# A change to a kernel

A Trainium2 kernel in Tile. Each change is traced through the code before it is run; then its result is given, and at the end why.

## The inputs

From the reference program:

~~~python
D_MODEL = 1024
BATCH = 1
SEQ = 512
DEPTH = 1
MIX_WIDTH = D_MODEL
RET_HEADS = 4
RET_DK = MIX_WIDTH // (2 * RET_HEADS)
RET_DV = MIX_WIDTH // (2 * RET_HEADS)
RET_WIDTH = RET_HEADS * RET_DV
RET_CHUNK = 128
DIFF_HEADS = 4
DIFF_DQK = MIX_WIDTH // (4 * DIFF_HEADS)
DIFF_DV = 2 * DIFF_DQK
DIFF_WIDTH = DIFF_HEADS * DIFF_DV
Q_BLOCK = 128
IN_SPLITS = [RET_HEADS * RET_DK, RET_HEADS * RET_DK, RET_WIDTH, RET_WIDTH,
             DIFF_HEADS * 2 * DIFF_DQK, DIFF_HEADS * 2 * DIFF_DQK, DIFF_WIDTH]
IN_COLS = sum(IN_SPLITS)
IN_OFFSETS = [int(o) for o in np.cumsum(IN_SPLITS)[:-1]]
PEER_HEADS = 8
PEER_TOPK = 16
N_KEYS = 128
N_EXPERTS = N_KEYS * N_KEYS
PEER_DQ = 256
PEER_TOKEN_BLOCK = 128
RMS_EPS = 1e-6
NEG_INF = -1e30
CHUNK = 64
EPS = 1e-6
N_HEADS_A = 8
N_KV_A = 2
HEAD_DIM = 64
ROT_DIM = HEAD_DIM // 4
ROPE_THETA = 500000.0
N_IDX_HEADS = 8
IDX_DIM = 32
IDX_ROT_DIM = IDX_DIM // 4
TOPK_MAX = 256
WIDTH_A = N_HEADS_A * HEAD_DIM
N_POOL_GROUPS = 4
def setup_inputs(seed=0):
    out = dict(first_inputs(seed))
    for name, value in second_inputs(seed + 1).items():
        if name != "x":
            out[name + "_2"] = value
    return out
def setup_inputs(seed=0):
    import zlib
    import numpy as np
    out = dict(_drawn_inputs(seed))
    spreads = {}
    factors = {'diff_lambda': 6.481,
     'diff_subln_g': 3.642,
     'norm_ffn_g': 3.312,
     'norm_g_2': 5.734,
     'merge_bias_2': 8.0,
     'q_norm_g_2': 8.0,
     'k_norm_g_2': 8.0}
    for name, (base, spread) in spreads.items():
        noise = np.random.default_rng([zlib.crc32(name.encode()), seed]).standard_normal(out[name].shape)
        drawn = base * np.exp(spread * noise) if base else spread * noise
        out[name] = __import__('jax').numpy.asarray(drawn.astype(out[name].dtype))
    for name, factor in factors.items():
        out[name] = (out[name] * factor).astype(out[name].dtype)
    return out
~~~

## The kernel

This version passes the check below. Parts that the changes do not touch are left out, as marked.

~~~python
from contextlib import ExitStack
import numpy as np
import concourse.bass as bass
import concourse.tile as tile
from concourse import mybir
F32 = mybir.dt.float32
F32R = mybir.dt.float32r
BF16 = mybir.dt.bfloat16
F16 = mybir.dt.float16
I32 = mybir.dt.int32
U32 = mybir.dt.uint32
AF = mybir.ActivationFunctionType
OP = mybir.AluOpType
AX = mybir.AxisListType
P = 128
D = 1024
T = 512
NT = T // P
EPS = 1e-6
NEG = -1e30
GONE = -3e38
TWO_PI = 2.0 * np.pi
LI = 0.8 - 0.6 * float(np.exp(-0.0))
def shape_constants():
# ... lines 25 to 36 left out
    parts["row"] = np.tile(np.arange(float(P)), (P, 1))
    half = r // 64
    parts["blk"] = np.where(half[None, :] <= half[:, None], 0.0, NEG)
    parts["iota"] = np.tile(np.arange(16.0), (P, 1))
    fa = np.float32(500000.0) ** (-np.arange(8, dtype=np.float32) / np.float32(8))
    fi = np.float32(500000.0) ** (-np.arange(4, dtype=np.float32) / np.float32(4))
    parts["freq"] = np.tile(np.concatenate([fa, fi]).astype(np.float32), (P, 1))
    cnt = np.stack([1.0 / np.minimum(np.arange(16) + 1, w) for w in (2, 4, 8, 16)])
    parts["icnt"] = np.tile(cnt.reshape(1, -1), (P, 1))
    at, out = {}, []
    n = 0
    for k, v in parts.items():
        v = np.asarray(v, np.float32)
        at[k] = (n, v.shape[1])
        n += v.shape[1]
        out.append(v)
    return np.ascontiguousarray(np.concatenate(out, axis=1)), at
def bcast_rows(ap, n):
    return bass.AP(tensor=ap.tensor, offset=ap.offset, ap=[[0, P], [1, n]])
class Net:
    def __init__(self, tc, ctx, a, const_at, dbg=None):
# ... lines 58 to 61 left out
        pool = lambda name, bufs=1, **k: ctx.enter_context(tc.tile_pool(name=name, bufs=bufs, **k))
# ... lines 63 to 66 left out
        self.ident = self.const(self.keep, "ident")
        self.xs, self.ei, self.gw, self.s = {}, {}, {}, {}
        self.xd = [self.dram.tile([P, D], F32, name=f"xd{t}") for t in range(NT)]
        self.xnd = {t: self.dram.tile([P, D], F32, name=f"xnd{t}") for t in GATHER}
        self.half = self.keep.tile([P, 16], F32, name="half")
        nc.gpsimd.memset(self.half, -0.5)
        self.picks, self.act = {}, {}
        self.turn = 0
        self.whole = True
        self.last = None
    def behind(self):
        return self.tc.issue_after(self.last.ins) if self.last else ExitStack()
    def load(self, pool, ts, src):
        for t in ts:
            xt = pool.tile([P, D], F32, name=f"x{t % 3}")
            self.nc.sync.dma_start(xt, src(t))
            self.xs[t] = xt
    def const(self, pool, name, **k):
        o, n = self.const_at[name]
        t = pool.tile([P, n], F32, name="c_" + name, **k)
        self.nc.sync.dma_start(t, self.a["consts"][:, o:o + n])
        return t
    def row(self, pool, ap, n, name, **k):
        t = pool.tile([P, n], F32, name=name, **k)
        self.nc.sync.dma_start(t, bcast_rows(ap, n))
        return t
    def show(self, name, ap, idx=None):
        if name in self.dbg:
            o = self.a["dbg_" + name]
            self.nc.sync.dma_start(o if idx is None else o[idx], ap)
    def acc(self):
        return self.ps.tile([P, 512], F32, name="acc", bufs=4)
    def sc(self):
        return self.ps.tile([P, 512], F32, name="sc", bufs=2)
    def sa(self, i):
        return self.acc() if i % 2 else self.sc()
    def tr(self):
        return self.ps.tile([P, 4, P], F32, name="tr", bufs=2)
    def split(self, hi, lo, src, eng=None):
        self.nc.scalar.activation(hi, src, AF.Copy)
        (eng or self.nc.vector).tensor_tensor(lo, src, hi.bitcast(F32), OP.subtract)
    def rstd(self, ss, n, width):
        nc = self.nc
        ms = self.wk.tile([P, 16], F32, name="ms", bufs=3)
        nc.vector.tensor_scalar(ms[:, :n], ss, 1.0 / width, EPS, op0=OP.mult, op1=OP.add)
        r = self.wk.tile([P, 16], F32, name="rstd", bufs=3)
        self.root = nc.gpsimd.tensor_tensor(r[:, :n], ms[:, :n], self.half[:, :n], OP.pow)
        return r
    def norm(self, out, x, g, scratch=None):
        nc = self.nc
        ss = self.wk.tile([P, 1], F32, name="ss", bufs=3)
        nc.scalar.activation(out if scratch is None else scratch, x, AF.Square, accum_out=ss)
        r = self.rstd(ss, 1, D)
        nc.vector.scalar_tensor_tensor(out, x, r[:, :1], g, op0=OP.mult, op1=OP.mult)
    def tsplit(self, hl, src, k0, i, bank=None, whole=None):
        nc = self.nc
        for j in range(0, src.shape[1] // P, 4):
# ... lines 124 to 127 left out
            if len(hl) == 1:
                nc.scalar.activation(hl[0][at], p, AF.Copy)
            else:
                self.split(hl[0][at], hl[1][at], p)
            if whole is not None:
                nc.scalar.activation(whole[:, j:j + 4, :], p, AF.Copy)
    def pair(self, n):
        if n == 1 and self.whole:
            if self.lone:
                return self.tp.tile([P, 8, P], F32, name="Tone"),
            return self.tp.tile([P, 8, P], F32, name="Thi", padded_shape=[P, 8, self.tpn * P]),
        hi = self.tp.tile([P, 8, n * P], F32R, name="Thi", padded_shape=[P, 8, self.tpn * P])
        lo = self.tp.tile([P, 8, n * P], F32R, name="Tlo", padded_shape=[P, 8, self.tpn * P])
        return hi, lo
    def weights(self, w, c0, n, nk, whole=False):
        nc = self.nc
        v = lambda b: b[:, :2 * n].rearrange("p (a n) -> p a n", a=2)
        for kk in range(0, nk, 2):
            self.turn += 1
            if whole and self.turn % 3:
                raw = v(self.ws.tile([P, D], F32R, name=("whi", "wlo")[self.turn % 3 - 1], bufs=3)).bitcast(F32)
            else:
                raw = v(self.wr.tile([P, D], F32, name="raw", bufs=self.nraw))
            self.loaded = nc.sync.dma_start(raw, w[kk * P:(kk + 2) * P, c0:c0 + n].rearrange("(a p) n -> p a n", p=P))
            parts = [raw]
            if not whole:
                parts = [v(self.ws.tile([P, D], F32R, name=x, bufs=3)) for x in ("whi", "wlo")]
                self.split(*parts, raw, nc.gpsimd if self.turn % self.lo_of[1] < self.lo_of[0] else None)
            for i in range(2):
                yield kk + i, [x[:, i, :] for x in parts]
    @staticmethod
    def passes(x, w):
        if len(x) == 1:
            return [(x[0], w[0])]
        return [(x[0], w[0]), (x[0], w[1]), (x[1], w[0])]
    def proj(self, hl, w, c0, n, nk, ntile, evac, k0=0):
        ps = [self.acc() for _ in range(ntile)]
        for k, parts in self.weights(w, c0, n, nk, len(hl) == 1):
            for i in range(ntile):
                ws = self.passes([x[:, k0 + k, i * P:(i + 1) * P] for x in hl], parts)
                for q, (x, y) in enumerate(ws):
                    self.nc.tensor.matmul(ps[i][:, :n], x, y, start=k == 0 and q == 0,
                                          stop=k == nk - 1 and q == len(ws) - 1)
        for i in range(ntile):
            evac(i, ps[i][:, :n])
    def projT(self, hl, w, c0, ntile, dst, scales, pool):
        nc = self.nc
        ncol = ntile * P
        if ntile == 1 and len(hl) == 2:
            def evac(i, p):
                t = pool.tile([P, 512], F32, name="once", bufs=OB, padded_shape=[P, 640])
                nc.scalar.activation(t, p, AF.Copy)
                q = self.tr()
                for c in range(4):
                    nc.tensor.transpose(q[:, c, :], t[:, c * P:(c + 1) * P], self.ident)
                if len(set(scales)) == 1:
                    nc.scalar.activation(dst, q, AF.Copy, scale=scales[0])
                else:
                    for c in range(4):
                        nc.scalar.activation(dst[:, c, :], q[:, c, :], AF.Copy, scale=scales[c])
            self.proj(hl, w, c0, 512, 8, 1, evac)
            return
        ps = [self.acc() for _ in range(4)]
        for k, parts in self.weights(w, c0, 512, 8, len(hl) == 1):
            for c in range(4):
                ws = self.passes([x[:, c * P:(c + 1) * P] for x in parts], [x[:, k, :] for x in hl])
                for q, (x, y) in enumerate(ws):
                    nc.tensor.matmul(ps[c][:, :ncol], x, y, start=k == 0 and q == 0, stop=k == 7 and q == len(ws) - 1)
        for c in range(4):
            nc.scalar.activation(dst[:, c, :], ps[c][:, :ncol], AF.Copy, scale=scales[c])
    def mixer_setup(self, pool):
        nc, a = self.nc, self.a
        self.b1 = pool
        self.rkT = pool.tile([P, 4, T], F32, name="rkT")
        self.dkT = pool.tile([P, 4, T], F32, name="dkT")
        self.rv = pool.tile([P, NT, 512], F32, name="rv")
        self.dv = pool.tile([P, NT, 512], F32, name="dv")
# ... lines 205 to 207 left out
        lam = pool.tile([P, 4], F32, name="lam")
        with self.tc.tile_pool(name="lp", bufs=1) as lpp:
            lp = self.row(lpp, a["diff_lambda"], 256, "lp")
            scr = lpp.tile([P, 64], F32, name="scr")
# ... lines 212 to 220 left out
    def masks(self):
        self.rmask, self.abias = self.const(self.b1, "ret"), self.const(self.b1, "ali")
    def mixer(self, ts):
# ... lines 224 to 229 left out
        hl = self.pair(n)
# ... lines 231 to 233 left out
        for i, t in enumerate(ts):
            h = self.hn.tile([P, D], F32, name="h")
            self.norm(h, self.xs[t], g)
            self.tsplit(hl, h, 0, i)
        if t0 == 0:
            self.masks()
        with tc.tile_pool(name="mq", bufs=1) as mq, tc.tile_pool(name="mw", bufs=2) as mw:
            dqT = mq.tile([P, 4, n * P], F32, name="dqT")
            mix = mq.tile([P, n, D], F32, name="mixed")
            def put(dst, i0=0, f=AF.Copy):
                return lambda i, p: nc.scalar.activation(dst[:, i0 + i, :], p, f)
            if t0:
                self.lo_of = LO2F
            self.projT(hl, w, 2560, n, self.dkT[:, :, cols], [1.0] * 4, self.hn)
            self.lead = self.loaded
            if t0 and LO2N == 1:
                self.lo_of = LO2
            self.proj(hl, w, 3072, 512, 8, n, put(self.dv, t0))
            if t0 and LO2N == 2:
                self.lo_of = LO2
            self.projT(hl, w, 2048, n, dqT, [64 ** -0.5 / s for s in slopes], mw)
            if MARK == 1: self.last = self.last or self.loaded
            soft, heads = {}, {}
            def front(i, t, h):
                w_ = (t + 1) * P
                pe = []
                sm = mw.tile([P, 2], F32, name="sm", bufs=DEEP + 2)
# ... lines 261 to 265 left out
                r = mw.tile([P, 3], F32, name="rc", bufs=DEEP + 2)
# ... lines 267 to 270 left out
            def back(i, t, h):
                if h == 0:
                    heads[0] = mw.tile([P, 512], F32, name="heads", bufs=1)
                e, r = soft.pop((i, h))
                aT = self.transposed(mw, e, t + 1)
                o = self.tr()[:, 0, :]
                for j in range(t + 1):
                    nc.tensor.matmul(o, aT[:, j, :], self.dv[:, j, h * P:(h + 1) * P], start=j == 0, stop=j == t)
                nc.scalar.activation(heads[0][:, h * P:(h + 1) * P], o, AF.Copy, scale=r)
                if h == 3:
                    self.headnorm(heads[0], lambda h: self.gs, mix[:, i, 512:1024])
# ... lines 282 to 284 left out
            qT = mq.tile([P, 4, n * P], F32, name="rqT")
            sg = mq.tile([P, n, 512], F32, name="sg")
# ... lines 287 to 294 left out
            for i, t in enumerate(ts):
# ... lines 296 to 298 left out
                for h in range(4):
                    s = self.sa(h)
                    for j in range(t + 1):
                        nc.tensor.matmul(s[:, j * P:(j + 1) * P], self.rkT[:, h, j * P:(j + 1) * P], qT[:, h, qs],
                                         start=True, stop=True)
                    pt = mw.tile([P, w_], F32, name="PT", padded_shape=[P, T])
# ... lines 305 to 311 left out
            for c in (0, 512):
                def add(i, p):
                    x = self.xs[ts[i]][:, c:c + 512]
                    nc.vector.tensor_tensor(x, p, x, OP.add)
                self.proj(hl, self.a["w_out"][0], c, 512, 8, n, add)
            for t in ts:
                self.show("x1", self.xs[t], slice(t * P, (t + 1) * P))
    def expo(self, pool, s, bias, n, sm, name, scale=1.0, bufs=2):
        nc = self.nc
        e = pool.tile([P, n], F32, name=name, padded_shape=[P, T], bufs=bufs)
        mx = pool.tile([P, 1], F32, name="mx", bufs=4)
        nc.vector.tensor_tensor_reduce(e, s, bias, -scale, -GONE, OP.add, OP.min, accum_out=mx)
        nc.scalar.activation(e, e, AF.Exp, bias=mx, scale=-1.0, accum_out=sm)
        return e
    def transposed(self, pool, src, n):
        nc = self.nc
        p = self.tr()
        for j in range(n):
            nc.tensor.transpose(p[:, j, :], src[:, j * P:(j + 1) * P], self.ident)
        t = pool.tile([P, n, P], F32, name="aT", padded_shape=[P, 4, P])
        nc.scalar.activation(t, p[:, :n, :], AF.Copy)
        return t
    def headnorm(self, o, scale, dst):
        nc = self.nc
        ss = self.wk.tile([P, 4], F32, name="hss", bufs=3)
        for h in range(4):
            s = slice(h * P, (h + 1) * P)
            nc.scalar.activation(dst[:, s], o[:, s], AF.Square, accum_out=ss[:, h:h + 1])
        r = self.rstd(ss, 4, P)
        for h in range(4):
            s = slice(h * P, (h + 1) * P)
            nc.vector.scalar_tensor_tensor(dst[:, s], o[:, s], r[:, h:h + 1], scale(h), op0=OP.mult, op1=OP.mult)
    def top16(self, lists):
        nc = self.nc
        for r in (slice(0, 8), slice(8, 16)):
            for v, ix, src in lists:
                nc.vector.max(v[:, r], src)
            for v, ix, src in lists:
                nc.vector.max_index(ix[:, r], v[:, r], src)
            if r.start == 0:
                for v, ix, src in lists:
                    nc.vector.match_replace(src, v[:, r], src, GONE)
    def select_setup(self, pool):
        nc = self.nc
        iota = self.const(pool, "iota")
        self.iota = self.keep.tile([P, 16], BF16, name="iotab")
        nc.vector.tensor_copy(self.iota, iota)
        self.skT = pool.tile([P, 16, P], F32, name="skT")
        for j in range(0, 16, 4):
            sk = self.skT[:, j:j + 4, :]
            with self.tc.issue_after(self.lead.ins):
                nc.sync.dma_start(sk, self.a["peer_subkeys"][0, j // 2:j // 2 + 2].rearrange("h p k d -> k (h p) d"))
            p = self.tr()
# ... lines 365 to 367 left out
    def scores(self, ts, sp, sw):
        nc, a, tc = self.nc, self.a, self.tc
        n = len(ts)
        hl = self.pair(n)
        with self.behind():
            g = self.row(sw, a["norm_ffn_g"], D, "grow", bufs=1)
        for i, t in enumerate(ts):
            xn = sw.tile([P, D], F32, name="xnt")
            self.norm(xn, self.xs[t], g)
            o = DENSE.index(t) * P if t in DENSE else None
            self.tsplit(hl, xn, 0, i, whole=None if o is None else self.xw[:, :, o:o + P])
            if t in GATHER:
                nc.sync.dma_start(self.xnd[t], xn)
            nc.sync.dma_start(self.xd[t], self.xs[t])
        self.normed = self.root.ins
        for t in ts:
            st = sp.tile([P, 16, P], F32, name=f"s{t}", bufs=1)
            self.s[t] = st
        for b in range(4):
            qT = sw.tile([P, 4, n * P], F32, name="pqT")
            self.projT(hl, a["peer_wq"][0], b * 512, n, qT, [1.0] * 4, sw)
            for i, t in enumerate(ts):
# ... lines 390 to 393 left out
                nc.scalar.activation(self.s[t][:, 4 * b:4 * b + 4, :].rearrange("p a b -> p (a b)"), p, AF.Copy)
        return hl
    def select(self, t, sw, idx, parts=1):
        nc = self.nc
        n = 8 // parts
        flat = lambda x: x.rearrange("p a b -> p (a b)")
        dense = t not in GATHER
        eng = [nc.gpsimd if t and c in SPOOL else nc.vector for c in "abcdefgh"]
        if not dense:
            ei, gws = self.picks[t]
            self.ei[t], self.gw[t] = ei, flat(gws)
        for part in range(parts):
            h0 = part * n
            full, f3 = [P, n, 16, 16], [P, n, 16]
            v = sw.tile([P, n, 2, 16], F32, name="v")
            ix = sw.tile([P, n, 2, 16], U32, name="ix")
            self.top16([(v[:, h, q, :], ix[:, h, q, :], self.s[t][:, 2 * (h0 + h) + q, :])
                        for h in range(n) for q in range(2)])
            cand = sw.tile([P, n, 136], F32, name="cand", bufs=1)
# ... lines 413 to 417 left out
            cv = sw.tile(f3, F32, name="cv")
            ci = sw.tile(f3, U32, name="ci")
            self.top16([(cv[:, h, :], ci[:, h, :], cand[:, h]) for h in range(n)])
            ixb = sw.tile([P, n, 2, 16], BF16, name="ixb", bufs=1)
            eng[2].tensor_copy(ixb, ix)
            cu = sw.tile([P, 3, n, 16], U32, name="cu", bufs=1)
# ... lines 424 to 426 left out
            cf = sw.tile([P, 3, n, 16], F32, name="cf", bufs=1)
            nc.vector.tensor_copy(cf, cu)
            ab = sw.tile([P, 2, n, 16], BF16, name="ab", bufs=1)
            d = sw.tile(f3, F32, name="d", bufs=1)
# ... lines 431 to 434 left out
            fnd = sw.tile([P, 3, n, 16], F32, name="fnd", bufs=2)
            for q in range(2):
                oh = sw.tile(full, BF16, name="oh", bufs=1)
# ... lines 438 to 442 left out
                nc.vector.tensor_tensor(fnd[:, q], oh[:, :, :, 0], oh[:, :, :, 1], OP.add)
            gw = fnd[:, 2] if dense else gws[:, h0:h0 + n]
            sm = sw.tile([P, n], F32, name="gsm")
            eng[7].tensor_tensor(gw, cv, cv[:, :, 0:1].to_broadcast(f3), OP.subtract)
# ... lines 447 to 450 left out
            if not dense:
                nc.vector.scalar_tensor_tensor(ei[:, h0 * 16:(h0 + n) * 16], flat(fnd[:, 0]), 128.0, flat(fnd[:, 1]),
                                               op0=OP.mult, op1=OP.add)
        if dense:
            self.show("gw", flat(gw), slice(t * P, (t + 1) * P))
            p = self.wide()
            for j in range(3):
                self.picked = nc.tensor.transpose(p[:, j, :], flat(fnd[:, j]), self.ident).ins
            o = DENSE.index(t) * P
            nc.scalar.activation(idx[:, 0:2, o:o + P], p[:, 0:2, :], AF.Copy)
            nc.scalar.activation(self.gk[:, o:o + P], p[:, 2, :], AF.Copy)
    def room(self, t, pool):
        self.picks[t] = pool.tile([P, P], I32, name=f"ei{t}"), pool.tile([P, 8, 16], F32, name=f"gw{t}")
        self.act[t] = pool.tile([P, P], F32, name=f"act{t}")
    def gather(self, t, hold):
        nc, a = self.nc, self.a
        ei, gw = self.ei[t], self.gw[t]
        act = self.act[t]
        pause = self.normed if t == 0 else None
        xn = self.ga.tile([P, D], F32, name="gx", bufs=1)
        nc.sync.dma_start(xn, self.xnd[t])
        for k in range(P):
            r = self.fetch(a["peer_u"][0], ei, k, self.mark if k >= hold else pause if k >= PAUSE else None)
            nc.vector.scalar_tensor_tensor(r, r, 1.0, xn, op0=OP.mult, op1=OP.mult, accum_out=act[:, k:k + 1])
        nc.scalar.activation(act, act, AF.Gelu)
        nc.vector.tensor_tensor(act, act, gw, OP.mult)
        x = self.ga.tile([P, D], F32, name="gx", bufs=1)
        nc.sync.dma_start(x, self.xd[t])
        for k in range(P):
            r = self.fetch(a["peer_v"][0], ei, k, self.mark if P + k >= hold else pause)
            nc.vector.scalar_tensor_tensor(x, r, act[:, k:k + 1], x, op0=OP.mult, op1=OP.add)
        if t == GATHER[-1]:
            self.xs = {t: x}
        else:
            nc.sync.dma_start(self.xd[t], x)
    def fetch(self, src, ei, k, hold):
        r = self.ga.tile([P, D], F32, name="rows", bufs=ROWS)
        with self.tc.issue_after(hold) if hold else ExitStack():
            self.nc.gpsimd.indirect_dma_start(out=r, out_offset=None, in_=src,
                                              in_offset=bass.IndirectOffsetOnAxis(ap=ei[:, k:k + 1], axis=0))
        return r
    def spread(self, idx, sa, sb, gb):
        nc = self.nc
        full = [P, P, 4]
        cr = gb.tile([P, 4, P], F32, name="A", bufs=AB)[:, 0, :]
        o, _ = self.const_at["row"]
        nc.sync.dma_start(cr, self.a["consts"][:, o:o + P])
        row4 = gb.tile(full, F16, name="row4", bufs=1)
        nc.scalar.activation(row4, cr[:, :, None].to_broadcast(full), AF.Copy)
        for t in range(0, sa.shape[2], 4):
            p = self.acc()
            E1 = gb.tile(full, F16, name="E1", bufs=AB)
            E2 = gb.tile([P, 4, P], F32, name="E2", bufs=AB)
            A = gb.tile([P, 4, P], F32, name="A", bufs=AB)
            nc.vector.tensor_tensor(E1, row4, idx[:, 0, None, t:t + 4].to_broadcast(full), OP.is_equal)
            nc.vector.tensor_tensor(E2, row4.rearrange("p a t -> p t a"),
                                    idx[:, 1, t:t + 4, None].to_broadcast(E2.shape), OP.is_equal)
            for i in range(4):
                nc.scalar.activation(A[:, i, :], E1[:, :, i], AF.Copy, scale=self.gk[:, t + i:t + i + 1])
            for i in range(4):
                nc.tensor.matmul(p[:, i * P:(i + 1) * P], E2[:, i, :], A[:, i, :], start=True, stop=True)
            g = p.rearrange("p (t a) -> p a t", t=4)
            d = sa[:, 0:EARLY, t:t + 4]
            nc.vector.tensor_tensor(d, g[:, 0:EARLY, :], d, OP.mult)
            nc.vector.tensor_copy(sa[:, EARLY:, t:t + 4], g[:, EARLY:SA, :])
            if t % 8:
                nc.vector.tensor_copy(sb[:, :, t:t + 4], g[:, SA:, :])
            else:
                nc.scalar.activation(sb[:, :, t:t + 4], g[:, SA:, :], AF.Copy)
            if t == HOLD:
                self.sb_last = sb[:, 0, t:t + 1]
                self.hold(gb)
    def wide(self):
        return self.ps.tile([P, 4, P], F32, name="acc", bufs=4)
    def up(self, e, hl, nt, dst, pool, half, bank=None):
        nc = self.nc
        u = self.st.tile([P, D], F32, name="raw", bufs=RAW)
        self.lastu = nc.sync.dma_start(u, self.a["peer_u"][0, e * P:(e + 1) * P, :])
        h = self.sc()
        for f in range(2):
            uT = [pool.tile([P, 4, P], x.dtype, name="uT", bufs=half) for x in hl]
            self.tsplit(uT, u[:, f * 512:(f + 1) * 512], 0, 0, bank)
            for k in range(4):
                ps = self.passes([x[:, k, :] for x in uT], [x[:, 4 * f + k, 0:nt] for x in hl])
                for q, (x, y) in enumerate(ps):
                    nc.tensor.matmul(h[:, :nt], x, y, start=f == k == q == 0, stop=f == 1 and k == 3 and q == len(ps) - 1)
        nc.scalar.activation(dst, h[:, :nt], AF.Gelu)
    def hold(self, gb):
        t = gb.tile([P, 1], F32, name="held")
        self.mark = self.nc.gpsimd.tensor_copy(t, self.sb_last).ins
    def early(self, e, hl, nt, wp, bufs, pool, half):
        w = wp.tile([P, nt], F32, name="w", bufs=bufs)
        self.up(e, hl, nt, w, pool, half)
        return w
    def dense(self, ts, hl, sa, sb, dn, ue):
        nc, a = self.nc, self.a
        n = len(ts)
        nt = n * P
        mm = nc.tensor.matmul
        slot = lambda e: sa[:, e, :] if e < SA else sb[:, e - SA, :]
        V = {}
        def vp(e):
            V[e] = dn.tile([P, D], F32, name="v", bufs=VB)
            nc.sync.dma_start(V[e], a["peer_v"][0, e * P:(e + 1) * P, :])
        def op(e):
            v, w = [V.pop(e)], [slot(e)]
            if e % MIX[1] < MIX[0]:
                for x in (v, w):
                    hl_ = [dn.tile(list(x[0].shape), F32R, name=f"h{x[0].shape[1]}", bufs=1),
                           dn.tile(list(x[0].shape), F32R, name=f"l{x[0].shape[1]}", bufs=1)]
                    self.split(*hl_, x[0])
                    x[:] = hl_
            for i in range(n):
                for c in range(2):
                    ps = self.passes([x[:, i * P:(i + 1) * P] for x in w], [x[:, c * 512:(c + 1) * 512] for x in v])
                    for q, (x, y) in enumerate(ps):
                        mm(o[i][c], x, y, start=e == q == 0, stop=e == P - 1 and q == len(ps) - 1)
        o = [[self.acc() for _ in range(2)] for _ in range(n)]
        for e in range(VB - 1):
            vp(e)
        done = first = EARLY + WX
        for e in range(P):
            if e + VB - 1 < P:
                vp(e + VB - 1)
            op(e)
            while done < P and done - first < (e + 1) * (P - first) / LASTUP:
                nc.vector.tensor_tensor(slot(done), slot(done), self.early(done, hl, nt, dn, 1, ue, HALFE), OP.mult)
                done += 1
        self.sums = dict(zip(ts, o))
    def after(self, t):
        nc = self.nc
        if t in self.xs:
            x = self.xs[t]
        else:
            x = self.hn.tile([P, D], F32, name="x2")
            nc.sync.dma_start(x, self.xd[t])
        for c, o in enumerate(self.sums.pop(t, ())):
            h = x[:, c * 512:(c + 1) * 512]
            nc.vector.tensor_tensor(h, o, h, OP.add)
        self.show("x2", x, slice(t * P, (t + 1) * P))
        return x
    def rope_tables(self, pool, keep):
        nc, a = self.nc, self.a
        pi = pool.tile([P, NT], I32, name="pi")
        nc.sync.dma_start(pi, a["positions_2"][0].rearrange("(n p) -> p n", p=P))
        freq = self.const(pool, "freq")
        pf = pool.tile([P, NT], F32, name="pf")
        nc.vector.tensor_copy(pf, pi)
        full = [P, NT, 12]
        ang = pool.tile(full, F32, name="ang")
        nc.vector.tensor_tensor(ang, pf[:, :, None].to_broadcast(full), freq[:, None, :].to_broadcast(full), OP.mult)
        k = pool.tile(full, F32, name="kk")
# ... lines 603 to 611 left out
        sin = keep.tile(full, F32, name="sin")
        cos = keep.tile(full, F32, name="cos")
# ... lines 614 to 621 left out
    def rope(self, pool, x, n, half, cos, sin):
        nc = self.nc
        f = [P, n, half]
        t1, t2 = x[:, :, 0:half], x[:, :, half:2 * half]
        c, s = cos[:, None, :].to_broadcast(f), sin[:, None, :].to_broadcast(f)
        w = pool.tile([P, 4, n, half], F32, name=f"rope{half}", bufs=1)
        nc.vector.tensor_tensor(w[:, 0], t1, c, OP.mult)
        nc.vector.tensor_tensor(w[:, 1], t2, s, OP.mult)
        nc.vector.tensor_tensor(w[:, 2], t1, s, OP.mult)
        nc.vector.tensor_tensor(w[:, 3], t2, c, OP.mult)
        nc.vector.tensor_tensor(t1, w[:, 0], w[:, 1], OP.subtract)
        nc.vector.tensor_tensor(t2, w[:, 2], w[:, 3], OP.add)
    def second_setup(self, pool):
        nc, a = self.nc, self.a
        self.gains = [self.row(self.hn, a[x], D, x, bufs=1) for x in ("final_norm_g", "norm_g_2")]
        self.psc = self.row(pool, a["pool_scale_2"], 512, "psc")
        gqk = pool.tile([P, 2, 64], F32, name="gqk")
        nc.sync.dma_start(gqk[:, 0], bcast_rows(a["q_norm_g_2"], 64))
        nc.sync.dma_start(gqk[:, 1], bcast_rows(a["k_norm_g_2"], 64))
        nc.vector.tensor_scalar(gqk[:, 0], gqk[:, 0], 64 ** -0.5, None, op0=OP.mult)
        self.gqk = gqk
        self.blk = self.const(pool, "blk")
        self.icnt = self.const(pool, "icnt")
        self.pw = pool.tile([P, 4, P], F32, name="pw")
        nc.sync.dma_start(self.pw, a["pool_w_2"][0].rearrange("g c d -> c g d"))
        self.kT = pool.tile([P, T], F32, name="kT2")
        self.kiT = pool.tile([P, T], F32, name="kiT")
        self.vn = pool.tile([P, NT, P], F32, name="vn")
        self.tail = pool.tile([P, 4, 16], F32, name="tail")
        nc.gpsimd.memset(self.tail, 0.0)
    def second(self, ts, bp, bw):
        nc, a = self.nc, self.a
# ... lines 654 to 657 left out
        hl = self.pair(n)
        g_fin, g_2 = self.gains
        G = bp.tile([P, n, 2 * D], F32, name="G", padded_shape=[P, GN, 2 * D])
        for i, t in enumerate(ts):
            x = self.after(t)
            h = G[:, i, 0:D] if i else self.hn.tile([P, D], F32, name="h2", bufs=1)
# ... lines 664 to 669 left out
        qk = bp.tile([P, n, 640], F32, name="qk", padded_shape=[P, GN, 640])
        qi = bp.tile([P, n, 296], F32, name="qi", padded_shape=[P, GN, 296])
        za = bp.tile([P, n, 512], F32, name="za", padded_shape=[P, GN, 512])
        zb = bp.tile([P, n, 512], F32, name="zb", padded_shape=[P, GN, 512])
        uT = bp.tile([P, 4, wide], F32, name="uT", padded_shape=[P, 4, 16 + GN * P])
        def put_q(i, p):
            nc.scalar.activation(qk[:, i, 0:512], p, AF.Copy)
        def put_kv(i, p):
            nc.scalar.activation(qk[:, i, 512:640], p[:, 0:128], AF.Copy)
            nc.vector.tensor_copy(self.vn[:, ts[i], :], p[:, 128:256])
            nc.vector.tensor_copy(qi[:, i, 0:20], p[:, 256:276])
        def put_qi(i, p):
            nc.scalar.activation(qi[:, i, 20:296], p, AF.Copy)
        self.proj(hl, w, 788, 276, 8, n, put_qi)
        self.proj(hl, w, 512, 276, 8, n, put_kv)
        qT = bp.tile([P, 4, ncol], F32, name="qT2", padded_shape=[P, 4, GN * P])
        qiT = bp.tile([P, 2, ncol], F32, name="qiT", padded_shape=[P, 2, GN * P])
        for i, t in enumerate(ts):
# ... lines 688 to 690 left out
            kr = bw.tile([P, 4, 32], F32, name="kr", bufs=1)
            nc.gpsimd.tensor_copy(kr, y[:, 8:9, :].to_broadcast([P, 4, 32]))
            p = self.tr()
            for c in range(2):
                nc.tensor.transpose(p[:, c, :], qi[:, i, c * P:(c + 1) * P], self.ident)
            nc.tensor.transpose(p[:, 2, :], kr.rearrange("p a d -> p (a d)"), self.ident)
            nc.scalar.activation(qiT[:, :, i * P:(i + 1) * P], p[:, 0:2, :], AF.Copy)
            nc.scalar.activation(self.kiT[:, t * P:(t + 1) * P], p[:, 2, :], AF.Copy)
        bm = self.index(ts, qiT, qi, bw)
        self.proj(hl, w, 0, 512, 8, n, put_q)
        for i, t in enumerate(ts):
            x = qk[:, i, :].rearrange("p (h d) -> p h d", d=64)
            sq = bw.tile([P, 10, 64], F32, name="once", bufs=OB)
            nc.vector.tensor_tensor(sq, x, x, OP.mult)
            ss = bw.tile([P, 10], F32, name="qss")
            nc.vector.tensor_reduce(ss, sq, AX.X, OP.add)
            r = self.rstd(ss, 10, 64)
            nc.vector.tensor_tensor(x, x, r[:, :10, None].to_broadcast([P, 10, 64]), OP.mult)
            nc.vector.tensor_tensor(x[:, 0:8], x[:, 0:8], self.gqk[:, 0, None, :].to_broadcast([P, 8, 64]), OP.mult)
            nc.vector.tensor_tensor(x[:, 8:10], x[:, 8:10], self.gqk[:, 1, None, :].to_broadcast([P, 2, 64]), OP.mult)
            self.rope(bw, x, 10, 8, self.cos[:, t, 0:8], self.sin[:, t, 0:8])
            xr = bw.tile([P, 4, 2, 64], F32, name="once", bufs=OB, padded_shape=[P, 5, 2, 64])
            nc.gpsimd.tensor_copy(xr, x[:, 0:8].rearrange("p (g c) d -> p c g d", g=2))
            p = self.tr()
            for c in range(4):
                nc.tensor.transpose(p[:, c, :], xr[:, c].rearrange("p g d -> p (g d)"), self.ident)
            nc.scalar.activation(qT[:, :, i * P:(i + 1) * P], p, AF.Copy)
            p = self.tr()
            nc.tensor.transpose(p[:, 0, :], qk[:, i, 512:640], self.ident)
            nc.scalar.activation(self.kT[:, t * P:(t + 1) * P], p[:, 0, :], AF.Copy)
        def put_za(i, p):
            nc.scalar.activation(za[:, i, :], p, AF.Silu)
        def put_zb(i, p):
            nc.scalar.activation(zb[:, i, :], p, AF.Silu)
            nc.gpsimd.tensor_tensor(zb[:, i, :], zb[:, i, :], self.psc, OP.mult)
        self.proj(hl, w, 1064, 512, 8, n, put_za)
        nc.vector.tensor_copy(uT[:, :, 0:16], self.tail)
        self.projT(hl, w, 1576, n, uT[:, :, 16:], [1.0] * 4, bw)
        nc.vector.tensor_copy(self.tail, uT[:, :, ncol:])
        self.proj(hl, w, 2088, 512, 8, n, put_zb)
        av = qk[:, :, 0:512]
        self.attend(ts, qT, bm, av, bw)
        for b in range(4):
            mb = self.row(bw, a["merge_bias_2"][0, b // 2, (b % 2) * 512:], 512, "once", bufs=OB, padded_shape=[P, 640])
            def put_g(i, p):
                d = G[:, i, b * 512:(b + 1) * 512]
                nc.vector.tensor_tensor(d, p, mb, OP.add)
                nc.scalar.activation(d, d, AF.Sigmoid)
            self.proj(hl, w, 2600 + b * 512, 512, 8, n, put_g)
        hl = self.pair(n)
        pl = self.pooled(uT, t0, ncol, bw)
        for i, t in enumerate(ts):
            p = self.acc()
            for c in range(4):
                nc.tensor.matmul(p[:, c * P:(c + 1) * P], pl[:, c, i * P:(i + 1) * P], self.pw[:, c, :], start=True, stop=True)
            bv = bw.tile([P, 512], F32, name="once", bufs=OB, padded_shape=[P, 640])
            nc.vector.tensor_tensor(bv, p, zb[:, i, :], OP.mult)
            self.show("b2", bv, slice(t * P, (t + 1) * P))
            self.tsplit(hl, bv, 4, i, self.wide)
        for c in (0, 512):
            def put_b(i, p):
                d = G[:, i, D + c:D + c + 512]
                nc.vector.tensor_tensor(d, p, d, OP.mult)
            self.proj(hl, a["w_branch_b_2"][0], c, 512, 4, n, put_b, k0=4)
        for i, t in enumerate(ts):
            nc.vector.tensor_tensor(av[:, i, :], av[:, i, :], za[:, i, :], OP.mult)
            self.show("a2", av[:, i, :], slice(t * P, (t + 1) * P))
            self.tsplit(hl, av[:, i, :], 0, i)
        for c in (0, 512):
            def put_a(i, p):
                d, o = G[:, i, c:c + 512], G[:, i, D + c:D + c + 512]
                nc.vector.tensor_tensor(d, p, d, OP.mult)
                nc.vector.tensor_tensor(d, o, d, OP.add)
            self.proj(hl, a["w_branch_a_2"][0], c, 512, 4, n, put_a)
        hl = self.pair(n)
        for i in range(n):
            self.tsplit(hl, G[:, i, 0:D], 0, i)
        for c in (0, 512):
            def put_o(i, p):
                o = bw.tile([P, 512], F32, name="once", bufs=OB, padded_shape=[P, 640])
                nc.sync.dma_start(o, self.xd[ts[i]][:, c:c + 512])
                nc.vector.tensor_tensor(o, p, o, OP.add)
                nc.sync.dma_start(a["out"][0, ts[i] * P:(ts[i] + 1) * P, c:c + 512], o)
            self.proj(hl, a["w_out_2"][0], c, 512, 8, n, put_o)
    @staticmethod
    def staged(steps, front, back):
        for k in range(len(steps) + DEEP):
            if k < len(steps):
                front(*steps[k])
            if k >= DEEP:
                back(*steps[k - DEEP])
    def index(self, ts, qiT, qi, pool):
        nc = self.nc
        sel = {}
        for i, t in enumerate(ts):
# ... lines 786 to 789 left out
            isc = pool.tile([P, n], F32, name="isc", padded_shape=[P, T])
            for h in range(8):
# ... lines 792 to 794 left out
                rl = pool.tile([P, n], F32, name="rl", padded_shape=[P, T])
                nc.scalar.activation(rl, s[:, :n], AF.Relu)
                if h == 0:
                    nc.vector.tensor_scalar(isc, rl, wi[:, 0:1], None, op0=OP.mult)
                else:
                    nc.vector.scalar_tensor_tensor(isc, rl, wi[:, h:h + 1], isc, op0=OP.mult, op1=OP.add)
            nc.vector.tensor_tensor(isc[:, n - P:n], isc[:, n - P:n], self.blk, OP.add)
            sel[t] = isc
        for _ in range(16):
            for isc in sel.values():
                m8 = pool.tile([P, 8], F32, name="m8", bufs=4)
                nc.vector.max(m8, isc)
                nc.vector.match_replace(isc, m8, isc, GONE)
        for isc in sel.values():
            nc.vector.tensor_scalar(isc, isc, GONE / 2, NEG, op0=OP.is_gt, op1=OP.mult)
        return {**sel, 0: self.blk}
    def attend(self, ts, qT, bm, av, pool):
        nc = self.nc
        sums, soft = {}, {}
        def front(i, t, h):
            n = (t + 1) * P
            if h == 0:
                sums[i] = pool.tile([P, 8], F32, name="asm")
            r = slice(64 * (h // 4), 64 * (h // 4) + 64)
            s = self.sc()
            nc.tensor.matmul(s[:, :n], qT[r, h % 4, i * P:(i + 1) * P], self.kT[r, :n], start=True, stop=True)
            sm = sums[i][:, h:h + 1]
            soft[i, h] = self.expo(pool, s[:, :n], bm[t][:, :n], n, sm, "pe", bufs=PEB)
            nc.vector.reciprocal(sm, sm)
        def back(i, t, h):
            eT = self.transposed(pool, soft.pop((i, h)), t + 1)
            o = self.tr()[:, 0, 0:64]
            for j in range(t + 1):
                nc.tensor.matmul(o, eT[:, j, :], self.vn[:, j, 64 * (h // 4):64 * (h // 4) + 64],
                                 start=j == 0, stop=j == t)
            nc.scalar.activation(av[:, i, h * 64:(h + 1) * 64], o, AF.Copy, scale=sums[i][:, h:h + 1])
        self.staged([(i, t, h) for i, t in enumerate(ts) for h in range(8)], front, back)
    def pooled(self, uT, t0, ncol, pool):
        nc = self.nc
        wide = 16 + ncol
        for c in range(4):
            u = uT[:, c, :]
            w = 2 << c
            cur, lead = u, 0
            for step in range(c + 1):
                sh = 1 << step
                nx = pool.tile([P, wide], F32, name="psum_", padded_shape=[P, 16 + GN * P])
                lead += sh
                nc.vector.tensor_tensor(nx[:, lead:], cur[:, lead:], cur[:, lead - sh:wide - sh], OP.add)
                cur = nx
            if t0 == 0:
                f = pool.tile([P, 16], F32, name="pfirst")
                nc.vector.tensor_tensor(f, cur[:, 16:32], self.icnt[:, c * 16:(c + 1) * 16], OP.mult)
                nc.vector.tensor_tensor(f, f, u[:, 16:32], OP.subtract)
            nc.vector.scalar_tensor_tensor(u[:, 16:], cur[:, 16:], 1.0 / w, u[:, 16:], op0=OP.mult, op1=OP.subtract)
            if t0 == 0:
                nc.vector.tensor_copy(u[:, 16:32], f)
        return uT[:, :, 16:]
ROWS = 4
RAW = 3
HALFE = 4
WX = 9
DEEP = 1
PEB = 2
P0B = 2
VB = 2
EARLY = 37
SA = 72
MIX = (1, 2)
LASTUP = 124
LO1 = (0, 1)
LO2 = (0, 1)
LO2F = (1, 2)
LO2N = 3
LO3 = (1, 1)
HOLD = 252
HOLDS = [168, 0]
AB = 3
DENSE = [1, 2]
GATHER = [0, 3]
WHOLE = True
OB = 2
SPOOL = "d"
WHOLE0 = True
PAUSE = 128
SP0 = 2
SP3 = 1
MARK = 4
GROUPS = [[0, 1, 2], [3]]
GN = max(len(g) for g in GROUPS)
def build(tc, a, const_at, dbg=None):
    with ExitStack() as ctx:
        n = Net(tc, ctx, a, const_at, dbg)
        pool = lambda name, bufs=1, **k: tc.tile_pool(name=name, bufs=bufs, **k)
        n.ga = ctx.enter_context(pool("ga", 2, side="right"))
        n.room(0, ctx.enter_context(pool("g0", side="right")))
        first(n, pool, ctx)
        n.wr = n.st
        n.tpn, n.nraw, n.whole, n.lone, n.lo_of = GN, RAW, WHOLE, False, LO3
        with pool("tp2") as n.tp, pool("hn2", 2) as n.hn, pool("ws2") as n.ws, pool("b2") as b2, \
                pool("bp") as bp, pool("bw", 2) as bw:
            for t, hold in zip(GATHER, HOLDS):
                n.gather(t, hold)
            with n.tc.issue_after(n.lastu.ins):
                n.second_setup(b2)
            for ts in GROUPS:
                n.second(ts, bp, bw)
def first(n, pool, ctx):
    n.tpn, n.nraw = 3, 4
    n.whole, n.lone = WHOLE0, True
    nd = len(DENSE) * P
    with ExitStack() as right:
        with pool("xe") as n.xe, pool("tp1") as n.tp, pool("ws1") as n.ws, pool("sk") as sk:
            n.wr = n.ws
            with pool("b1") as b1, pool("hn") as n.hn:
                n.mixer_setup(b1)
                n.lo_of = LO1
                n.mixer([0])
                n.select_setup(sk)
                with pool("sp") as sp, pool("se", 2) as se:
                    with pool("sw", 2) as sw:
                        n.scores([0], sp, sw)
                    n.select(0, se, None, SP0)
                n.lo_of = LO2
                n.mixer([1, 2, 3])
            g3 = ctx.enter_context(pool("g3", side="right"))
            n.room(3, g3)
            n.st = ctx.enter_context(pool("st", side="right"))
            picks = right.enter_context(ExitStack())
            ix = picks.enter_context(pool("idx", side="right"))
            idx = ix.tile([P, 2, nd], F16, name="idx")
            n.gk = ix.tile([P, nd], F32, name="gk")
            n.xw = ix.tile([P, 8, nd], F32, name="xw")
            keys = ExitStack()
            late = keys.enter_context(pool("late", side="right"))
            se = keys.enter_context(pool("se", side="right"))
            with pool("sw", 2) as sw:
                n.scores([1, 2, 3], late, sw)
            with pool("rt") as rt:
                n.rope_tables(rt, g3)
        with pool("ue") as ue, pool("sa") as sap:
            sa = sap.tile([P, SA, nd], F32, name="sa")
            for e in range(EARLY):
                n.up(e, [n.xw], nd, sa[:, e, :], ue, HALFE, n.wide if e % 2 else None)
            for t in DENSE + [3]:
                n.select(t, se, idx, SP3 if t == 3 else 1)
            keys.close()
            with pool("sb") as sbp:
                sb = sbp.tile([P, P - SA, nd], F32, name="sb")
                with pool("gb", 2) as gb:
                    with n.tc.issue_after(n.picked):
                        ahead = [n.early(EARLY + i, [n.xw], nd, gb, WX, ue, HALFE) for i in range(WX)]
                    n.spread(idx, sa, sb, gb)
                    for i, w in enumerate(ahead):
                        n.nc.vector.tensor_tensor(sa[:, EARLY + i, :], sa[:, EARLY + i, :], w, OP.mult)
                with pool("dx") as dx:
                    dh = [dx.tile([P, 8, nd], F32R, name=f"dh{i}") for i in range(2)]
                    n.split(*dh, n.xw)
                    picks.close()
                    with pool("dn", 2) as dn:
                        n.dense(DENSE, dh, sa, sb, dn, ue)
_INS = ["x", "norm_mix_g", "w_in", "diff_lambda", "diff_subln_g", "w_out", "norm_ffn_g", "peer_wq", "peer_subkeys",
        "peer_u", "peer_v", "final_norm_g", "positions_2", "norm_g_2", "w_in_2", "merge_bias_2", "q_norm_g_2",
        "k_norm_g_2", "pool_w_2", "pool_scale_2", "w_branch_a_2", "w_branch_b_2", "w_out_2"]
def kernel(**inputs):
    import concourse.bacc as _bacc
    from concourse.bass_utils import run_bass_kernel_spmd as _run
    nc = _bacc.Bacc("TRN2", target_bir_lowering=False, num_devices=1)
    consts, const_at = shape_constants()
    arrays, a = {}, {}
    for name in _INS:
        v = np.ascontiguousarray(inputs[name])
        arrays["in_" + name] = v
        a[name] = nc.dram_tensor("in_" + name, v.shape, mybir.dt.from_np(v.dtype), kind="ExternalInput").ap()
    arrays["consts"] = consts
    a["consts"] = nc.dram_tensor("consts", consts.shape, F32, kind="ExternalInput").ap()
    a["out"] = nc.dram_tensor("out", (1, T, D), F32, kind="ExternalOutput").ap()
    with tile.TileContext(nc, schedule_with_timeline_sim=True) as tc:
        build(tc, a, const_at)
    r = _run(nc, [arrays], core_ids=[0])
    return r.results[0]["out"]
~~~

## The check

Each version is built for the chip and then run in the instruction-level simulator with its race detector on. The run must end, and the outputs must be finite and agree with the reference within bounds. A version can fail by a data race, a semaphore race, a deadlock, NaN or inf, wrong values, a read of memory that it has not written, or a refusal by the build. The simulator fills memory that was never written with NaN and refuses most reads of bytes that still belong to an earlier tile. Tile gives a tile its slot at its first write; tiles of one tag take their slots in the order in which the code first writes them, while other ready work may be reordered; a deadlock over slots is found when the kernel is built.

## Change 1, to the kernel above

~~~diff
--- before.py
+++ after.py
@@ -477,6 +477,10 @@
         x = self.ga.tile([P, D], F32, name="gx", bufs=1)
         nc.sync.dma_start(x, self.xd[t])
         for k in range(P):
+            if t == GATHER[-1] and k == REST:
+                self.xs = {}
+                yield
+                hold, self.mark = 0, self.scaled
             r = self.fetch(a["peer_v"][0], ei, k, self.mark if P + k >= hold else pause)
             nc.vector.scalar_tensor_tensor(x, r, act[:, k:k + 1], x, op0=OP.mult, op1=OP.add)
         if t == GATHER[-1]:
@@ -534,10 +538,15 @@
                 ps = self.passes([x[:, k, :] for x in uT], [x[:, 4 * f + k, 0:nt] for x in hl])
                 for q, (x, y) in enumerate(ps):
                     nc.tensor.matmul(h[:, :nt], x, y, start=f == k == q == 0, stop=f == 1 and k == 3 and q == len(ps) - 1)
-        nc.scalar.activation(dst, h[:, :nt], AF.Gelu)
+        h = h[:, :nt]
+        nc.scalar.activation(h if dst is None else dst, h, AF.Gelu)
+        return h
     def hold(self, gb):
         t = gb.tile([P, 1], F32, name="held")
         self.mark = self.nc.gpsimd.tensor_copy(t, self.sb_last).ins
+    def link(self, e, hl, nt, dst, pool, half):
+        h = self.up(e, hl, nt, None, pool, half)
+        self.nc.vector.tensor_tensor(dst, dst, h, OP.mult)
     def early(self, e, hl, nt, wp, bufs, pool, half):
         w = wp.tile([P, nt], F32, name="w", bufs=bufs)
         self.up(e, hl, nt, w, pool, half)
@@ -568,7 +577,7 @@
         o = [[self.acc() for _ in range(2)] for _ in range(n)]
         for e in range(VB - 1):
             vp(e)
-        done = first = EARLY + WX
+        done = first = EARLY + WX + LINK
         for e in range(P):
             if e + VB - 1 < P:
                 vp(e + VB - 1)
@@ -722,7 +731,7 @@
             nc.scalar.activation(za[:, i, :], p, AF.Silu)
         def put_zb(i, p):
             nc.scalar.activation(zb[:, i, :], p, AF.Silu)
-            nc.gpsimd.tensor_tensor(zb[:, i, :], zb[:, i, :], self.psc, OP.mult)
+            self.scaled = nc.gpsimd.tensor_tensor(zb[:, i, :], zb[:, i, :], self.psc, OP.mult).ins
         self.proj(hl, w, 1064, 512, 8, n, put_za)
         nc.vector.tensor_copy(uT[:, :, 0:16], self.tail)
         self.projT(hl, w, 1576, n, uT[:, :, 16:], [1.0] * 4, bw)
@@ -730,6 +739,7 @@
         self.proj(hl, w, 2088, 512, 8, n, put_zb)
         av = qk[:, :, 0:512]
         self.attend(ts, qT, bm, av, bw)
+        next(self.rest, None)
         for b in range(4):
             mb = self.row(bw, a["merge_bias_2"][0, b // 2, (b % 2) * 512:], 512, "once", bufs=OB, padded_shape=[P, 640])
             def put_g(i, p):
@@ -854,6 +864,8 @@
 RAW = 3
 HALFE = 4
 WX = 9
+LINK = 2
+REST = 56
 DEEP = 1
 PEB = 2
 P0B = 2
@@ -894,7 +906,8 @@
         with pool("tp2") as n.tp, pool("hn2", 2) as n.hn, pool("ws2") as n.ws, pool("b2") as b2, \
                 pool("bp") as bp, pool("bw", 2) as bw:
             for t, hold in zip(GATHER, HOLDS):
-                n.gather(t, hold)
+                n.rest = n.gather(t, hold)
+                next(n.rest, None)
             with n.tc.issue_after(n.lastu.ins):
                 n.second_setup(b2)
             for ts in GROUPS:
@@ -947,6 +960,8 @@
                     n.spread(idx, sa, sb, gb)
                     for i, w in enumerate(ahead):
                         n.nc.vector.tensor_tensor(sa[:, EARLY + i, :], sa[:, EARLY + i, :], w, OP.mult)
+                for e in range(EARLY + WX, EARLY + WX + LINK):
+                    n.link(e, [n.xw], nd, sa[:, e, :] if e < SA else sb[:, e - SA, :], ue, HALFE)
                 with pool("dx") as dx:
                     dh = [dx.tile([P, 8, nd], F32R, name=f"dh{i}") for i in range(2)]
                     n.split(*dh, n.xw)
~~~

### Trace

1. Hunks in the diff's order.
- `gather`: a `yield` at t == 3, k == `REST`; it sets `self.xs = {}`, and on resumption sets `hold, self.mark = 0, self.scaled`. Touches tags `gx` (one slot) and `rows` (four slots).
- `up`: with `dst` None, Gelu goes in place into the PSUM tile of tag `sc`; the slice is returned.
- `link`: new; a Vector multiply of a slot by that PSUM slice.
- `dense`: `first` moves from 46 to 48.
- `put_zb`: records `self.scaled`.
- `second`: `next(self.rest, None)` after `attend`.
- Constants: `LINK = 2`, `REST = 56`.
- `build`: creates the generators and advances each once.
- `first`: two `link` calls between the close of `gb` and the opening of `dx`.

2. Does turning `gather` into a generator still emit all of tile 0? `n.rest = n.gather(0, 168)` runs nothing by itself, and `next(n.rest, None)` runs the body. The guard `t == GATHER[-1]` is 0 == 3, so no yield is met and both 128-trip loops are emitted. The final branch stores x to `self.xd[0]`, and StopIteration becomes None. Tile 0 is complete before anything of `second`.

3. Tile 3: the U loop, `act` Gelu, the multiply by `gw` and the load of x from `xd[3]` are emitted. V trips k = 0 to 55 follow. At k = 56 the generator stops before `fetch`. On resumption the same trip fetches k = 56 and accumulates, then 57 up to 127. That is 56 + 72 = 128 terms, none twice and none lost. The yield lies in no `with` block, since the `issue_after` in `fetch` has closed, so no ordering context leaks.

4. What does `self.xs` hold while the generator is paused? Without the reset it would still hold tiles from `xe`, a pool that closes inside `first`. The reset `self.xs = {}` precedes the yield, so `after(0)`, `after(1)` and `after(2)` take the branch `nc.sync.dma_start(x, self.xd[t])`. `xd[0]` was stored in step 2, and `xd[1]`, `xd[2]` in `scores`. When resumed to its end, `self.xs = {t: x}` with t = 3. This occurs inside `second([0, 1, 2])`, ahead of `second([3])`, whose `after(3)` then reads the finished x. In that second call `next(self.rest, None)` meets an exhausted generator and does nothing.

5. Can x, `act` or `ei` lose their bytes during the pause? x sits in `ga`, tag `gx`, one slot; the only tiles of that tag are made in `gather`, and none follows x of tile 3. `ga` is entered on `ctx`. `act`, `ei` and `gw` come from `room(3, g3)`, and `g3` is entered on `ctx` as well. All outlive `second`.

6. Is `self.scaled` defined, and on the right engine? `self.proj(hl, w, 2088, 512, 8, n, put_zb)` runs its evacuations at once for i = 0, 1, 2, before `attend` and `next`. The last leaves `.ins` of a `nc.gpsimd.tensor_tensor`, the form `self.root.ins` already uses. `fetch` issues `nc.gpsimd.indirect_dma_start`, so `issue_after` adds an edge on the same engine. With `hold` = 0, P + 56 = 184 >= 0 picks `self.mark`, now `scaled`, for all 72 trips. No other printed line reads `self.mark` afterwards.

7. Does that edge close a cycle? `scaled` needs `zb`, `psc` and the `w_in_2` projection of group 0, 1, 2. Those need `xd[0..2]`, which no resumed instruction writes. The fetch of k = 56 needs a `rows` slot, freed by the Vector accumulate of k = 52, whose fetch waits only on the older `mark`. Fetch 60 needs the accumulate of 56, which needs x and fetch 56. Everything points backwards. Only group [3] needs the finished x, and it is coded later. GpSimd work of group [3], such as the `kr` copy, is also later than the fetches. No cycle.

8. Is the edge needed for data? It is only an ordering preference: the row data goes through a `rows` tile, whose write-to-read and reuse dependencies Tile tracks. Removing or adding it changes no value.

9. `up` with `dst` None: `activation(h, h, AF.Gelu)` has input and output in PSUM, fp32 both. The Trainium skill's PSUM page lets ScalarE read and write PSUM with 4-byte dtypes, so this is legal. h is `[P, 256]` of a bank that 8 matmuls filled, starting with `start` at f = k = q = 0 and `stop` at f = 1, k = 3. Every column read was written. The Vector multiply takes `dst` from SBUF and h from PSUM: the same page allows at most one PSUM tensor input, and there is one. PE, ScalarE and Vector access the tile in a chain that Tile orders.

10. `link` loop: e = 46 and 47, both below `SA` = 72, so `sa[:, 46, :]` and `sa[:, 47, :]`. Who writes them first? `spread` does `tensor_copy(sa[:, EARLY:, t:t + 4], ...)` for t = 0, 4, ..., 252, which covers slots 37 to 71 in all 256 columns. The multiply comes after, so the factor is G times Gelu(up), as for the `ahead` slots 37 to 45. Shapes agree, 256 on both sides.

11. Are `link`'s sources alive? `n.xw` is in `ix`, held by `picks`, and `picks.close()` comes after `n.split(*dh, n.xw)`. `ue` and `st` are open. `gb` has closed, but `link` allocates nothing there. Tags `raw`, `uT`, `sc` and `tr` have existing slots and sizes; no space is added. The `sc` tile is freed by the Vector multiply, which waits for nothing later, so two slots rotate.

12. Dense with `first` = 48: P - first = 80. Trip e = 0: threshold 0.645, so one slot (48) is done. Trip 62: 63·80/124 = 40.6, so done = 89, above 63. Before `op(e)`, done is 48 + ceil(e·80/124): for e = 100 that is 48 + 65 = 113, and at e = 122 the threshold 79.35 gives done = 128. Hence slot e is always multiplied before `op(e)`, including e = 127. Slots 46 and 47 are handled once only, by `link`. `self.lastu` is still set last in `dense`.

13. Does pausing hold PSUM? `gather` uses none. The four `acc` sums of tiles 1 and 2 are consumed in `after` exactly where they are coded, ahead of `attend`. Lines 664 to 669 of `second` are left out and are not judged; whatever they store for t = 0..2 cannot reach x of tile 3 through a printed line, since x was loaded to SBUF before the yield in code order.

14. Weighing: no fault was found. The riskiest new access is the read of x by `after(3)` once its accumulation is split; `self.xs = {t: x}`, reached through `next(self.rest, None)` in the first group, closes it. Next is the in-place PSUM Gelu, closed by the fp32 access rule and the single PSUM input. The forecast is that the version passes.

Verdict before the run: it passes the check (chance of passing: 92 in 100).

### Result

The version passed the check. It also gave the right result on a Trainium2 chip.

## Why change 1 passed

A near version deadlocked:

~~~text
DeadlockException: Deadlock detected!
Tile x0_1111 (needed by I-1112, InstDMACopy from kernel.py::82) is waiting for a slot of tag 'x0' (without tag= or offset=, a tile's tag is its name) of pool 'xe' (bufs=1); all of that tag's slots are held by x0_125.
Tile whi_1285 (needed by I-1287, InstActivation from kernel.py::106) is waiting for a slot of tag 'whi' (without tag= or offset=, a tile's tag is its name) of pool 'ws1' (bufs=3); all of that tag's slots are held by whi_1195, whi_1225, whi_1255.
[cut]
~~~

From that version to this one:

~~~diff
--- before.py
+++ after.py
@@ -479,4 +479,5 @@
         for k in range(P):
             if t == GATHER[-1] and k == REST:
+                self.xs = {}
                 yield
                 hold, self.mark = 0, self.scaled
~~~

The fragile place is the pause in `gather` at tile 3. Before the change the generator was a plain loop, so `self.xs = {t: x}` ran before any `second`. Now `second([0, 1, 2])` starts while the generator is paused, and `after` decides by `if t in self.xs`.

`load` names its tiles `f"x{t % 3}"`, so tiles 0 and 3 share tag `x0` of pool `xe`, which has one slot. Without the reset, `self.xs` still maps 0 to the first `x0` tile, and `after(0)` would return it to `second`, which goes on to use it (tile 0 has no entry in `self.sums`, so `after(0)` itself only hands it on). A slot is given up only after all its tile's accessors, so that late read keeps the slot, while the second `x0` tile, for tile 3, must be filled long before. The late read depends on work behind that fill.

The near version's message shows this: `x0_1111`, needed by an `InstDMACopy`, waits for the slot held by `x0_125`. The message does not name the late reader; it is likely the left-out code of `second` that uses what `after(0)` returns, since the only differing line is `self.xs = {}`. The `whi_1285` wait is likely a follow-on.

With the reset, `after(0)` to `after(2)` load from `self.xd[t]`, and `self.xs = {t: x}` returns before `after(3)`. The rule comes from the code's tags and the tile-release rule, confirmed by the message.

The trace in hindsight. Step 4 decided it: it asked what `self.xs` holds during the pause and closed it with the reset and the `self.xd[t]` branch. It named the closing pool `xe` but not the shared tag `x0`, which is the exact mechanism.

Step 12 is false in one place: under "Before `op(e)`" it says "at e = 122 the threshold 79.35 gives done = 128". Before `op(122)` the threshold is 122·80/124 = 78.71 and done is 127; 79.35 and 128 belong to the loop after `op(122)`. Its conclusion stands.

Step 13 set aside left-out lines of `second`; step 11 counted tags partly through `tsplit`, which is partly left out. The pass settles for the build that steps 7 and 11 meet no slot deadlock.

To carry over. When a loop is turned into a generator and paused, check every field it used to set before later code ran. A dictionary still holding an old tile can add a late read that pins a one-slot tag already needed by a newer tile.
